# A change to a kernel

A Trainium2 kernel in raw Bass. Each change is traced through the code before it is run; then its result is given, and at the end why.

## The inputs

From the reference program:

~~~python
D_MODEL = 1024
BATCH = 1
SEQ = 512
DEPTH = 1
D_CONV = D_MODEL
CONV_WIDTH = 3
HEAD_DIM = 64
N_HEADS = D_MODEL // HEAD_DIM
N_KV_HEADS = N_HEADS // 8
GROUP = N_HEADS // N_KV_HEADS
WINDOW = 128
BLOCK = 128
N_BUCKETS = 32
MAX_DISTANCE = 128
D_FF = 4 * D_MODEL
EPS = 1e-6
NEG_INF = -1e30
Q_COLS = N_HEADS * HEAD_DIM
KV_COLS = N_KV_HEADS * HEAD_DIM
IN_COLS = 3 * D_CONV + Q_COLS + 2 * KV_COLS + 2 * D_MODEL
SPLITS = (D_CONV, 2 * D_CONV, 3 * D_CONV,
          3 * D_CONV + Q_COLS,
          3 * D_CONV + Q_COLS + KV_COLS,
          3 * D_CONV + Q_COLS + 2 * KV_COLS,
          3 * D_CONV + Q_COLS + 2 * KV_COLS + D_MODEL)
kernel_name = "hybrid_conv_swa_gated_block"
_drawn_inputs = setup_inputs
def setup_inputs(seed: int = 0) -> dict:
    key = jax.random.key(seed)
    ks = jax.random.split(key, 14)
    f32 = jnp.float32
    nrm = lambda k, shape, scale: jax.random.normal(k, shape, f32) * scale
    return {
        "x": nrm(ks[0], (BATCH, SEQ, D_MODEL), 1.0),
        "attn_norm_g": 1.0 + nrm(ks[1], (DEPTH, D_MODEL), 0.05),
        "w_in": nrm(ks[2], (DEPTH, D_MODEL, IN_COLS), D_MODEL ** -0.5),
        "conv_w": nrm(ks[3], (DEPTH, CONV_WIDTH, D_CONV), CONV_WIDTH ** -0.5),
        "w_conv_out": nrm(ks[4], (DEPTH, D_CONV, D_MODEL), D_CONV ** -0.5),
        "attn_sinks": nrm(ks[5], (DEPTH, N_HEADS), 0.5),
        "rel_bias": nrm(ks[6], (N_BUCKETS, N_HEADS), 0.5),
        "w_attn_out": nrm(ks[7], (DEPTH, Q_COLS, D_MODEL), Q_COLS ** -0.5),
        "w_o": nrm(ks[8], (DEPTH, D_MODEL, D_MODEL), D_MODEL ** -0.5),
        "mlp_norm_g": 1.0 + nrm(ks[9], (DEPTH, D_MODEL), 0.05),
        "w_up": nrm(ks[10], (DEPTH, D_MODEL, D_FF), D_MODEL ** -0.5),
        "w_down": nrm(ks[11], (DEPTH, D_FF, D_MODEL), D_FF ** -0.5),
        "final_norm_g": 1.0 + nrm(ks[12], (D_MODEL,), 0.05),
    }
def setup_inputs(seed=0):
    import zlib
    import numpy as np
    out = dict(_drawn_inputs(seed))
    spreads = {}
    factors = {'attn_sinks': 8.0}
    for name, (base, spread) in spreads.items():
        noise = np.random.default_rng([zlib.crc32(name.encode()), seed]).standard_normal(out[name].shape)
        drawn = base * np.exp(spread * noise) if base else spread * noise
        out[name] = __import__('jax').numpy.asarray(drawn.astype(out[name].dtype))
    for name, factor in factors.items():
        out[name] = (out[name] * factor).astype(out[name].dtype)
    return out
~~~

## The kernel

This version passes the check below. Parts that the changes do not touch are left out, as marked.

~~~python
from contextlib import ExitStack
import numpy as np
import concourse.bass as bass
from concourse import mybir
F32 = mybir.dt.float32
F32R = mybir.dt.float32r
ALU = mybir.AluOpType
ACT = mybir.ActivationFunctionType
P = 128
D = 1024
T = 512
KT = D // P
TB = T // P
HEADS, KV, HD = 16, 2, 64
# ... lines 15 to 17 left out
EPS, NEG = 1e-6, -1e30
SCALE = HD ** -0.5
# ... lines 20 to 22 left out
COL_GA = COL_GC + D
SC = 256
S_KV, S_Q = 0, 1
S_MIX = S_Q + 4
# ... lines 27 to 33 stand in the diff
    ratio = np.log(np.maximum(n, exact).astype(np.float32) / exact) / np.log(MAX_DIST / exact)
    large = np.minimum(exact + (ratio * (BUCKETS - exact)).astype(np.int32), BUCKETS - 1)
    return np.where(n < exact, n, large)
# ... lines 37 to 42 left out
def raw_slot(c):
# ... lines 44 to 47 left out
    if c < 2 * S_OUT:
        return (c - 2 * S_MIX) % 3
    return (0, 1, 3, 2)[(c - 2 * S_OUT) % 4]
def raw_uses(c):
# ... lines 52 to 66 stand in the diff
    def __init__(self, reg, first, end):
        self.reg, self.first, self.end = reg, first, end
def at(f, x, step, it):
    if isinstance(it, int):
        return f(x + step * it)
    v = [f(x + step * i) for i in range(it.first, it.end)]
    slope = v[1] - v[0]
    assert all(b - a == slope for a, b in zip(v, v[1:]))
    return it.reg * slope + (v[0] - slope * it.first)
def keys_of(n):
    return ((1,), P) if isinstance(n, int) and n == 0 else ((0, 1), 0)
def index(it):
    return it if isinstance(it, int) else it.reg
def first_of(it):
    return it if isinstance(it, int) else it.first
def build(nc, x, attn_norm_g, w_in, conv_w, w_conv_out, attn_sinks, rel_bias, w_attn_out, w_o,
          mlp_norm_g, w_up, w_down, final_norm_g, out):
    ctx = ExitStack()
    with ctx:
        base = -(-nc.sbuf_base // 64) * 64
        top = [base]
        def place(name, shape, dt=F32, offset=None):
            size = 4 * int(np.prod(shape[1:]))
            if offset is None:
# ... lines 91 to 96 stand in the diff
        qa_at = top[0]
# ... lines 98 to 104 stand in the diff
        khi = place("khi", [P, KV, T], F32R)
        vnat = place("vnat", [P, TB, KV * HD])
        xn = place("xn", [P, TB, D], offset=one_at)
        ysplit = place("ysplit", [P, 2, KT, T], F32R, offset=one_at)
        top[0] = max(top[0], one_at + 4 * 2 * KT * T)
        two_at = top[0]
        klo = place("klo", [P, KV, T], F32R)
        pr = place("pr", [P, 2, 4, 2 * P])
        pt = place("pt", [P, 2, 2, 4 * P], F32R)
        vs = place("vs", [P, 2, KV, 2, HD], F32R)
# ... lines 115 to 135 stand in the diff
        top_m = place("top_m", [P, 2, 4])
        neg_m = place("neg_m", [P, 2, 4])
        snk_d = place("snk_d", [P, 2, 4])
        den = place("den", [P, 2, 4])
        tot = place("tot", [P, 2, 4])
# ... lines 141 to 147 stand in the diff
        x_in = [sem(f"x_in{b}") for b in range(TB)]
        raw_in = [sem(f"raw_in{i}") for i in range(4)]
        rows_in, table_in, bias_out, bias_in, res_in, out_done = (
            sem(n) for n in ("rows_in", "table_in", "bias_out", "bias_in", "res_in", "out_done"))
        hi_ready, lo_ready, row_part = sem("hi_ready"), sem("lo_ready"), sem("row_part")
        half_ready = [sem(f"half_ready{j}") for j in range(2)]
        free_act = [sem(f"free_act{j}") for j in range(2)]
# ... lines 155 to 161 left out
        qk_ready, logits, shift_ready, exp_ready = (sem(n) for n in
                                                    ("qk_ready", "logits", "shift_ready", "exp_ready"))
        tot_ready, rec_ready, p_ready = sem("tot_ready"), sem("rec_ready"), sem("p_ready")
        t_ready, pt_hi, pt_ready, pv_ready, pv_out = (sem(n) for n in
                                                      ("t_ready", "pt_hi", "pt_ready", "pv_ready", "pv_out"))
        low_out = sem("low_out")
        sp_hi, sp_ready = sem("sp_hi"), sem("sp_ready")
# ... lines 169 to 180 stand in the diff
        def wait_apart(eng, s, value):
            wait(eng, s, value)
            if not isinstance(value, int):
                eng.sem_inc(passed, 1)
        def f32(ap):
# ... lines 186 to 191 stand in the diff
            def load_chunk(c, step, it, src):
                its = [it] if isinstance(it, int) else range(it.first, it.end)
                backs = [raw_back(c + step * i) for i in its]
                n = raw_slot(c + step * first_of(it))
                assert all(raw_slot(c + step * i) == n for i in its)
                if backs[0] is not None:
                    wait_apart(sp, lo_ready, at(lambda v: v - min(backs) + 1, c, step, it))
                dst = raw[n][:, :].rearrange("p (k n) -> p k n", k=src.shape[1])
                sp.dma_start(dst, src).then_inc(raw_in[n], 16)
            def load_t(s, step, it, w, col):
                v = w.rearrange("(k p) n -> p k n", p=P)
                for a in range(2):
                    load_chunk(2 * s + a, 2 * step, it, v[:, 4 * a:4 * a + 4, cols(col, SC)])
            def load_row(s, step, it, w, row_tile, col):
                v = w.rearrange("(k p) n -> p k n", p=P)
                for a in range(2):
                    load_chunk(2 * s + a, 2 * step, it, v[:, cols(row_tile + 2 * a, 2), col:col + 512])
# ... lines 209 to 225 left out
            with sp.Fori(0, 4) as n:
                it = Pass(n, 0, 4)
                load_t(S_OUT, 4, it, w_in, n * SC + COL_GC)
                load_t(S_OUT + 1, 4, it, w_conv_out, n * SC)
                load_t(S_OUT + 2, 4, it, w_in, n * SC + COL_GA)
# ... lines 231 to 245 stand in the diff
        @block.gpsimd
        def _(pool):
            g = nc.gpsimd
            g.memset(ident[:, :], 0.0).then_inc(ident_step, 1)
            g.memset(eps[:, :], EPS).then_inc(ident_step, 1)
# ... lines 251 to 268 left out
        def _(pe):
            mm = nc.tensor.matmul
            def transposed_strip(s, step, it, t, tstep, rhs, hooks={}, k_wait=None,
                                 bank_wait=None, by_chunk=False, swapped=False):
                first = first_of(it)
                w = wgt[weight_slot(s + step * first)][:, :, :].rearrange("p c (k n) -> p c k n", k=KT)
                quarters = [(j, e) for j in range(2) for e in range(2)]
                if by_chunk:
                    quarters = [(j, e) for e, j in quarters]
# ... lines 278 to 298 left out
            def row_strip(s, step, it, m, ch, kh, lhs, k_wait=None, hooks={}):
                w = wgt[weight_slot(s + step * first_of(it))][:, :, :].rearrange("p c (k n) -> p c k n", k=4)
                for b in range(TB):
                    acc = bank[4 + b if ch == 0 else b]
                    if kh == 0 and (not isinstance(m, int) or m > 0):
                        wait(pe, row_free, 8 * (m - 1) + (4 * ch + b + 1))
                    for kk in range(4):
                        k = 4 * kh + kk
                        if b == 0 and kk % 2 == 0:
                            wait(pe, lo_ready, at(lambda v: 2 * v + kk // 2 + 1, s, step, it))
                        if b == 0 and k_wait:
                            k_wait(k)
                        lh = lhs[:, 0, k, b * P:(b + 1) * P]
                        ll = lhs[:, 1, k, b * P:(b + 1) * P]
                        mm(acc[:, :], lh, w[:, 0, kk, :], start=(k == 0), stop=False)
                        mm(acc[:, :], ll, w[:, 0, kk, :], start=False, stop=False)
                        last = mm(acc[:, :], lh, w[:, 1, kk, :], start=False, stop=(k == KT - 1))
                        if k == KT - 1:
                            last.then_inc(row_ready, 1)
                        elif kk == 3 and b == TB - 1:
                            last.then_inc(row_part, 1)
                    for f in hooks.get(b, ()):
                        f()
# ... lines 322 to 406 left out
            def branch_group(it, hooks={}):
                transposed_strip(S_OUT, 4, it, 17, 4, h, hooks=hooks)
                transposed_strip(S_OUT + 1, 4, it, 18, 4, ysplit,
                                 k_wait=lambda k: pe.wait_ge(sp_ready, k // 4 + 1) if k % 4 == 0 else None)
                transposed_strip(S_OUT + 2, 4, it, 19, 4, h)
                transposed_strip(S_OUT + 3, 4, it, 20, 4, asplit,
                                 k_wait=lambda k: pe.wait_ge(sp_ready, k // 4 + 3) if k % 4 == 0 else None)
# ... lines 414 to 416 left out
            def residual_transposes(b, ch):
                pe.wait_ge(row_free, 4 * ch + b + 1)
                if ch == 0 and b == 0:
                    pe.wait_ge(row_free, TB)
                if ch == 1 and b == 0:
                    pe.wait_ge(h2_ready, 4)
                for f in range(4):
                    last = nc.tensor.transpose(bank[4 + f][:, b * P:(b + 1) * P],
                                               res[:, b, 512 * ch + f * P:512 * ch + (f + 1) * P], ident[:, :])
                last.then_inc(rt_ready, 1)
            def rt(b, ch):
                return lambda: residual_transposes(b, ch)
            row_strip(S_WO, 0, 0, 0, 0, 0, mix, k_wait=lambda k: pe.wait_ge(mix_ready, k + 1))
# ... lines 430 to 448 stand in the diff
            def slot_free(s, step, it):
# ... lines 450 to 462 stand in the diff
                    c, c1 = 2 * s + e, 2 * s1 + e
                    wait(act, raw_in[raw_slot(c1)], at(lambda v: 16 * raw_uses(v), c, 2 * step, it))
                    if e == 0:
                        slot_free(s - 2, step, it)
                    a(wgt[weight_slot(s1)][:, 0, 1024 * e:1024 * e + 1024], raw[raw_slot(c1)][:, :],
                      ACT.Copy).then_inc(hi_ready, 1)
            act.dma_start(prow[0:KT, :], attn_norm_g.rearrange("a (k p) -> (a k) p", p=P)).then_inc(rows_in, 16)
            act.dma_start(prow[KT:2 * KT, :], mlp_norm_g.rearrange("a (k p) -> (a k) p", p=P)).then_inc(rows_in, 16)
            act.dma_start(prow[2 * KT:5 * KT, :], conv_w.rearrange("a t (k p) -> (a t k) p", p=P)).then_inc(rows_in, 16)
            scratch = tz[:, :, :].rearrange("p a n -> p (a n)")[:, 0:D]
            act.wait_ge(ident_step, 2)
            a(rms[:, 0, 0:1], eps[:, :], ACT.Sqrt)
            for b in range(TB):
                act.wait_ge(x_in[b], 16)
                a(ta[:, :, :].rearrange("p a n -> p (a n)"), xn[:, b, :], ACT.Square,
                  accum_out=ssq[:, b:b + 1]).then_inc(sq_done, 1)
# ... lines 479 to 491 left out
            for kg in range(KV):
                for up in range(2):
                    a(khi[HD * up:HD * up + HD, kg, :], bank[1][HD * kg:HD * kg + HD, :], ACT.Copy,
                      scale=SCALE).then_inc(k_hi, 1)
# ... lines 496 to 600 left out
            def norm_hi(ch):
                act.wait_ge(rt_ready, TB * (ch + 1))
                for f in range(4):
                    k = 4 * ch + f
                    a(h[:, 0, k, :], bank[4 + f][:, :], ACT.Copy, scale=pcol[:, g2 + k:g2 + k + 1]).then_inc(h2_hi, 1)
# ... lines 606 to 660 stand in the diff
            def lo_chunks(s, step=0, it=0, chunks=(0, 1)):
                s1 = s + step * first_of(it)
                for e in chunks:
                    wait(dve, hi_ready, at(lambda w: 2 * w + e + 1, s, step, it))
                    w = wgt[weight_slot(s1)]
                    v.tensor_tensor(w[:, 1, 1024 * e:1024 * e + 1024], raw[raw_slot(2 * s1 + e)][:, :],
                                    f32(w[:, 0, 1024 * e:1024 * e + 1024]), ALU.subtract).then_inc(lo_ready, 1)
# ... lines 668 to 683 left out
            for kg in range(KV):
                src = slice(HD * kg, HD * kg + HD)
# ... lines 686 to 843 left out
            def norm_lo(ch):
                for f in range(4):
                    k = 4 * ch + f
                    dve.wait_ge(h2_hi, k + 1)
                    v.scalar_tensor_tensor(out=h[:, 1, k, :], in0=bank[4 + f][:, :], scalar=pcol[:, g2 + k:g2 + k + 1],
                                           in1=f32(h[:, 0, k, :]), op0=ALU.mult, op1=ALU.subtract).then_inc(h2_ready, 1)
            def add_mixers(ch):
                for b in range(TB):
# ... lines 852 to 912 stand in the diff
    import concourse.bacc as bacc
    from concourse.bass_utils import run_bass_kernel_spmd
# ... lines 915 to 926 left out
~~~

## The check

Each version is built for the chip and then run in the instruction-level simulator with its race detector on. The run must end, and the outputs must be finite and agree with the reference within bounds. A version can fail by a data race, a semaphore race, a deadlock, NaN or inf, wrong values, a read of memory that it has not written, or a refusal by the build. The simulator fills memory that was never written with NaN and refuses most reads of bytes that still belong to an earlier tile.

## Change 1, to the kernel above

~~~diff
--- before.py
+++ after.py
@@ -27,7 +27,14 @@
 S_OUT = S_MIX + 3 * 4
 S_WO = S_OUT + 4 * 4
 S_MLP = S_WO + 4
-STRIPS = S_MLP + 8 * 4
+QUARTERS = 4
+UPS = 4
+PRODUCTS = ("M1", "N2", "M6", "M5", "M7", "M3", "N4")
+M1, N2, M6, M5, M7, M3, N4 = range(7)
+PER_QUARTER = UPS + 7
+SPLITS_AHEAD = 4
+S_SLOT = (0, 1, 2, 3, 0, 1, 2)
+DRAINS = 7
 def t5_bucket(dist):
     n = np.maximum(dist, 0)
     exact = BUCKETS // 2
@@ -52,15 +59,23 @@
     return sum(raw_slot(x) == raw_slot(c) for x in range(c + 1))
 def raw_back(c):
     return next((d for d in range(1, c + 1) if raw_slot(c - d) == raw_slot(c)), None)
-KINDS = (["kv"] + ["q"] * 4 + ["c", "x", "b"] * 4 + ["gc", "co", "ga", "ao"] * 4 + ["up"] * 16)
+KINDS = (["kv"] + ["q"] * 4 + ["c", "x", "b"] * 4 + ["gc", "co", "ga", "ao"] * 4)
 FREES = {"kv": "AD", "q": "AD", "c": "AA", "x": "DD", "b": "DD", "gc": "AA", "co": "DD", "ga": "AA",
-         "ao": "DD", "up": "AA"}
-def row_matrix(s):
-    if S_WO <= s < S_MLP:
-        return 0
-    return (s - S_MLP) // 8 + 1 if s >= S_MLP and (s - S_MLP) % 8 >= 4 else None
+         "ao": "DD"}
 def transposed_before(s):
-    return sum(row_matrix(x) is None for x in range(s))
+    return min(s, S_WO)
+def raw_homes(q):
+    at = {"u0": 0, "u1": 1, "u2": 2, "u3": 3, "B11": 4, "B12": 5, "B22": 6, "B21": 7}
+    for _ in range(q):
+        at = {"u0": at["u3"], "u1": at["B11"], "u2": at["B21"], "u3": at["u1"],
+              "B11": at["u0"], "B12": at["B12"], "B22": at["B22"], "B21": at["u2"]}
+    at["T1"], at["T2"], at["T4"], at["T3"] = at["u0"], at["u1"], at["u2"], at["B12"]
+    return at
+MOVING = ("B11", "B21", "T2", "T1", "T3", "B22", "T4")
+LOADS = ("u0", "u1", "u2", "u3", "B11", "B12", "B22", "B21")
+def loads_into(q, name):
+    home = raw_homes(q)[name]
+    return sum(raw_homes(i)[x] == home for i in range(q + 1) for x in LOADS)
 def frees(engine, half, t):
     return sum(FREES[KINDS[x]][half] == engine for x in range(t + 1))
 class Pass:
@@ -91,6 +106,7 @@
                 offset = top[0]
                 top[0] = -(-(offset + size) // 64) * 64
             return nc.alloc_sbuf_tensor_at(name, shape, dt, offset=offset)
+        ring_at = top[0]
         raw = [place(f"raw{i}", [P, 1024]) for i in range(4)]
         wgt = [place(f"wgt{i}", [P, 2, 2048], F32R) for i in range(3)]
         h = place("h", [P, 2, KT, T], F32R)
@@ -98,7 +114,7 @@
         qa = place("qa", [P, KT, T])
         y = place("y", [P, KT, T])
         mix = place("mix", [P, 2, KT, T], F32R, offset=qa_at)
-        hid = place("hid", [P, 2, KT, T], F32R, offset=qa_at)
+        hid = place("hid", [P, KT, T], offset=qa_at)
         one_at = top[0]
         bias = place("bias", [P, HEADS, 2 * P])
         qs = place("qs", [P, KT, 2, P], F32R)
@@ -115,21 +131,37 @@
         pv_low = place("pv_low", [HD, T])
         asplit = place("asplit", [P, 2, KT, T], F32R, offset=two_at)
         res = place("res", [P, TB, D], offset=two_at)
-        gfin = place("gfin", [P, D], offset=two_at + 4 * TB * D)
+        slot_at = [qa_at + 4 * KT * T, qa_at + 6 * KT * T, two_at + 4 * TB * D, two_at + 4 * TB * D + 2 * KT * T]
+        s_sum_tile = [place(f"s_sum_tile{i}", [P, 4, 2 * P], offset=o + 2 * 4 * 4 * P) for i, o in enumerate(slot_at)]
+        s_hi_tile = [place(f"s_hi_tile{i}", [P, 4, 2 * P], F32R, offset=o) for i, o in enumerate(slot_at)]
+        s_lo_tile = [place(f"s_lo_tile{i}", [P, 4, 2 * P], F32R, offset=o + 2 * 4 * 4 * P) for i, o in enumerate(slot_at)]
         top[0] = max(top[0], two_at + 4 * 2 * KT * T)
         ta = place("ta", [P, 2, T])
+        tz_at = top[0]
         tz = place("tz", [P, 2, T + 2])
+        rbc = place("rbc", [P, TB, P], offset=tz_at + 4 * T)
+        ty_at = top[0]
         ty = place("ty", [P, 2, T])
+        gfin = place("gfin", [P, D], offset=ty_at)
+        BUF = 4 * 2048
+        home_at = [one_at, one_at + 2 * BUF, ring_at + 4 * BUF, ring_at + 6 * BUF,
+                   ring_at, ring_at + BUF, ring_at + 2 * BUF, ring_at + 3 * BUF]
+        high_at = [one_at + BUF, one_at + 3 * BUF, ring_at + 5 * BUF, ring_at + 7 * BUF]
+        home_raw = [place(f"home_raw{i}", [P, 2048], offset=o) for i, o in enumerate(home_at)]
+        home_lo = [place(f"home_lo{i}", [P, 2048], F32R, offset=o) for i, o in enumerate(home_at)]
+        high = [place(f"high{i}", [P, 2048], F32R, offset=o) for i, o in enumerate(high_at)]
         ident = place("ident", [P, P])
-        prow = place("prow", [5 * KT, P])
         pcol = place("pcol", [P, 5 * KT])
         rbt = place("rbt", [HEADS, BUCKETS])
+        rrow_at = top[0]
+        prow = place("prow", [5 * KT, P])
         ext = place("ext", [HEADS, 3 * P])
+        rrow = place("rrow", [P, T], offset=rrow_at)
         sink = place("sink", [P, HEADS])
         eps = place("eps", [P, 1])
         ssq = place("ssq", [P, TB])
         rms = place("rms", [P, 2, TB])
-        ss2 = place("ss2", [P, TB])
+        ss2 = place("ss2", [P, 3, TB])
         rr2 = place("rr2", [P, 2, TB])
         ss3 = place("ss3", [P, 2, TB])
         rms3 = place("rms3", [P, 3, TB])
@@ -141,7 +173,10 @@
         rec = place("rec", [P, 2, 4])
         g1, g2 = 0, KT
         bias_rows = nc.dram_tensor("bias_rows", (HEADS, 3 * P), F32)
-        bank = [ctx.enter_context(nc.psum_tensor(f"bank{i}", [P, T], F32)) for i in range(8)]
+        pair = [ctx.enter_context(nc.psum_tensor(f"pair{i}", [P, 2, T], F32)) for i in range(4)]
+        bank = [pair[i // 2][:, i % 2, :] for i in range(8)]
+        R_CHAIN, R_FIVE, R_TWO = 1, 2, 3
+        REGION = {M1: R_CHAIN, N2: R_TWO, M6: R_CHAIN, M5: R_FIVE, M7: R_CHAIN, M3: R_FIVE, N4: R_CHAIN}
         B_SC, B_PT, B_PV, B_VT = 2, 4, 6, 7
         def sem(name):
             return ctx.enter_context(nc.semaphore(name))
@@ -169,12 +204,18 @@
         mix_f, mix_hi, mix_ready = sem("mix_f"), sem("mix_hi"), sem("mix_ready")
         row_ready, row_free = sem("row_ready"), sem("row_free")
         rt_ready, h2_hi, h2_ready = sem("rt_ready"), sem("h2_hi"), sem("h2_ready")
-        ss2_ready, rr2_step = sem("ss2_ready"), sem("rr2_step")
-        sqr, hid_hi, hid_ready = sem("sqr"), sem("hid_hi"), sem("hid_ready")
+        ss2_ready, rr2_step, rbc_ready = sem("ss2_ready"), sem("rr2_step"), sem("rbc_ready")
+        rrow_t, rrow_ready = sem("rrow_t"), sem("rrow_ready")
+        home_in = [sem(f"home_in{i}") for i in range(8)]
+        m_hi, m_lo, t_sum = sem("m_hi"), sem("m_lo"), sem("t_sum")
+        up_done = [sem(f"up_done{j}") for j in range(2)]
+        relu_done = [sem(f"relu_done{j}") for j in range(2)]
+        squared, s_sum, s_hi, s_lo = sem("squared"), sem("s_sum"), sem("s_hi"), sem("s_lo")
+        prod, drained, gfin_in = sem("prod"), sem("drained"), sem("gfin_in")
         passed = sem("passed")
         root_done, root3_part, root3_done = sem("root_done"), sem("root3_part"), sem("root3_done")
         ss3_ready, gained, fin_step = sem("ss3_ready"), sem("gained"), sem("fin_step")
-        out_left, out_right = sem("out_left"), sem("out_right")
+        out_early, out_late = sem("out_early"), sem("out_late")
         def wait(eng, s, value):
             if not isinstance(value, int) or value > 0:
                 eng.wait_ge(s, value)
@@ -186,6 +227,17 @@
             return ap.bitcast(F32)
         def cols(start, size):
             return bass.ds(start, size)
+        def wait_used(eng, n):
+            if n >= 0:
+                q, i = divmod(n, PER_QUARTER)
+                if i < UPS:
+                    eng.wait_ge(up_done[1], UPS * q + i + 1)
+                else:
+                    eng.wait_ge(prod, 14 * q + 2 * (i - UPS) + 2)
+        def corner(i, j):
+            return res[:, 2 * i:2 * i + 2, 512 * j:512 * j + 512]
+        def early(b):
+            return 0 if b < 2 else 1
         block = ctx.enter_context(nc.Block())
         @block.sync
         def _(sp):
@@ -231,15 +283,49 @@
                 load_t(S_OUT + 3, 4, it, w_attn_out, n * SC)
             for i in range(4):
                 load_row(S_WO + i, 0, 0, w_o, 4 * (i % 2), 512 * (i // 2))
-            with sp.Fori(0, 4) as i:
-                it = Pass(i, 0, 4)
-                for u in range(4):
-                    load_t(S_MLP + u, 8, it, w_up, i * D + SC * u)
-                for u in range(4):
-                    load_row(S_MLP + 4 + u, 8, it, w_down, i * KT + 4 * (u % 2), 512 * (u // 2))
+            def load_up(q, u):
+                home = raw_homes(q)[f"u{u}"]
+                src = w_up.rearrange("(k p) n -> p k n", p=P)[:, :, cols(q * D + SC * u, SC)]
+                sp.dma_start(home_raw[home][:, :].rearrange("p (k n) -> p k n", k=KT), src).then_inc(home_in[home], 16)
+            def load_down(q, kh, nh):
+                home = raw_homes(q)[f"B{kh + 1}{nh + 1}"]
+                src = w_down.rearrange("(k p) n -> p k n", p=P)[:, cols(q * KT + 4 * kh, 4), 512 * nh:512 * nh + 512]
+                sp.dma_start(home_raw[home][:, :].rearrange("p (k n) -> p k n", k=4), src).then_inc(home_in[home], 16)
+            sp.wait_ge(half_ready[1], transposed_before(S_OUT + 13) + 1)
+            load_up(0, 0)
+            load_up(0, 1)
+            sp.wait_ge(row_part, 1)
+            load_up(0, 2)
+            sp.wait_ge(row_part, 2)
+            load_up(0, 3)
+            sp.wait_ge(lo_ready, 2 * S_MLP)
+            load_down(0, 0, 0)
+            load_down(0, 0, 1)
+            sp.wait_ge(row_ready, 8)
+            load_down(0, 1, 1)
+            load_down(0, 1, 0)
+            for q in range(1, QUARTERS):
+                n = PER_QUARTER * (q - 1) + UPS
+                wait_used(sp, n - 1)
+                load_up(q, 0)
+                wait_used(sp, n + M1)
+                load_up(q, 1)
+                wait_used(sp, n + N2)
+                load_up(q, 2)
+                wait_used(sp, n + M6)
+                load_up(q, 3)
+                wait_used(sp, n + M5)
+                load_down(q, 0, 0)
+                wait_used(sp, n + M7)
+                load_down(q, 0, 1)
+                wait_used(sp, n + M3)
+                load_down(q, 1, 1)
+                wait_used(sp, n + N4)
+                load_down(q, 1, 0)
+            sp.dma_start(gfin[:, :], bass.AP(final_norm_g.tensor, 0, [[0, P], [1, D]])).then_inc(gfin_in, 16)
             for b in range(TB):
-                for ch in range(2):
-                    sp.wait_ge((out_left, out_right)[ch], b + 1)
+                for ch in (early(b), 1 - early(b)):
+                    sp.wait_ge(out_early if ch == early(b) else out_late, b + 1)
                     sp.dma_start(out[b * P:(b + 1) * P, 512 * ch:512 * ch + 512],
                                  res[:, b, 512 * ch:512 * ch + 512]).then_inc(out_done, 16)
             sp.wait_ge(out_done, 16 * 2 * TB)
@@ -430,19 +516,72 @@
             row_strip(S_WO + 1, 0, 0, 0, 0, 1, mix, k_wait=lambda k: pe.wait_ge(mix_ready, k + 1))
             row_strip(S_WO + 2, 0, 0, 0, 1, 0, mix, hooks={1: [rt(0, 0), rt(1, 0)], 2: [rt(2, 0), rt(3, 0)]})
             row_strip(S_WO + 3, 0, 0, 0, 1, 1, mix, hooks={1: [rt(0, 1)], 2: [rt(1, 1)], 3: [rt(2, 1)]})
-            def mlp_quarter(it, hooks={}):
-                for u in range(4):
-                    transposed_strip(S_MLP + u, 8, it, 33 + u, 4, h, hooks=hooks if u == 0 else {},
-                                     by_chunk=isinstance(it, int) and u == 0,
-                                     k_wait=lambda k: pe.wait_ge(h2_ready, k + 1) if u == 0 else None,
-                                     bank_wait=lambda j: pe.wait_ge(row_free, index(it) * 8 + (5 + j))
-                                     if u == 0 else None)
-                for u in range(4):
-                    row_strip(S_MLP + 4 + u, 8, it, index(it) + 1, u // 2, u % 2, hid,
-                              k_wait=lambda k: pe.wait_ge(hid_ready, index(it) * 8 + (k + 1)) if u < 2 else None)
-            mlp_quarter(0, {0: [rt(3, 1)]})
-            with pe.Fori(1, 4) as i:
-                mlp_quarter(Pass(i, 1, 4))
+            def row_transposes():
+                pe.wait_ge(rbc_ready, 1)
+                pe.wait_ge(h2_ready, KT)
+                for b in range(TB):
+                    last = nc.tensor.transpose(bank[7][:, b * P:(b + 1) * P], rbc[:, b, :], ident[:, :])
+                last.then_inc(rrow_t, 1)
+            def up_strip(q, u):
+                n = PER_QUARTER * q + u
+                whi = high[n % SPLITS_AHEAD][:, :].rearrange("p (k n) -> p k n", k=KT)
+                wlo = home_lo[raw_homes(q)[f"u{u}"]][:, :].rearrange("p (k n) -> p k n", k=KT)
+                pe.wait_ge(m_lo, n + 1)
+                first = n == 0
+                quarters = [(j, e) for e in range(2) for j in range(2)] if first else \
+                    [(j, e) for j in range(2) for e in range(2)]
+                for at_, (j, e) in enumerate(quarters):
+                    if e == 0 and first:
+                        pe.wait_ge(row_free, 5 + j)
+                    elif e == 0:
+                        pe.wait_ge(relu_done[j], UPS * q + u)
+                    for k in range(4 * e, 4 * e + 4):
+                        if first and j == 0:
+                            pe.wait_ge(h2_ready, k + 1)
+                        wh, wl = whi[:, k, j * P:(j + 1) * P], wlo[:, k, j * P:(j + 1) * P]
+                        mm(bank[j], wh, h[:, 0, k, :], start=(k == 0), stop=False)
+                        mm(bank[j], wh, h[:, 1, k, :], start=False, stop=False)
+                        last = mm(bank[j], wl, h[:, 0, k, :], start=False, stop=(k == KT - 1))
+                    if e == 1:
+                        last.then_inc(up_done[j], 1)
+                    if first and at_ == 0:
+                        residual_transposes(3, 1)
+                    if first and at_ == 2:
+                        row_transposes()
+            def product(q, i, fresh):
+                n = PER_QUARTER * q + UPS + i
+                slot = S_SLOT[i]
+                thi = high[n % SPLITS_AHEAD][:, :].rearrange("p (k n) -> p k n", k=4)
+                tlo = home_lo[raw_homes(q)[MOVING[i]]][:, :].rearrange("p (k n) -> p k n", k=4)
+                pe.wait_ge(m_lo, n + 1)
+                pe.wait_ge(s_lo, 7 * q + i + 1)
+                for b in range(2):
+                    acc = pair[REGION[i]][:, b, :]
+                    for k in range(4):
+                        sh, sl = s_hi_tile[slot][:, k, b * P:(b + 1) * P], s_lo_tile[slot][:, k, b * P:(b + 1) * P]
+                        mm(acc, sh, thi[:, k, :], start=(fresh and k == 0), stop=False, skip_group_check=not fresh)
+                        mm(acc, sl, thi[:, k, :], start=False, stop=False, skip_group_check=not fresh)
+                        last = mm(acc, sh, tlo[:, k, :], start=False, stop=(k == 3), skip_group_check=not fresh)
+                    last.then_inc(prod, 1)
+            for q in range(QUARTERS):
+                for u in range(UPS):
+                    up_strip(q, u)
+                if q == 0:
+                    pe.wait_ge(row_free, 2 * TB)
+                    pe.wait_ge(rrow_ready, 1)
+                wait(pe, drained, DRAINS * q)
+                more = 1 if q == QUARTERS - 1 else 0
+                product(q, M1, True)
+                product(q, N2, q == 0)
+                pe.wait_ge(drained, DRAINS * q + 1)
+                product(q, M6, False)
+                product(q, M5, True)
+                pe.wait_ge(drained, DRAINS * q + 2 + more)
+                product(q, M7, False)
+                pe.wait_ge(drained, DRAINS * q + 3 + more)
+                product(q, M3, False)
+                pe.wait_ge(drained, DRAINS * q + 5 + more)
+                product(q, N4, True)
         @block.scalar
         def _(act):
             a = nc.scalar.activation
@@ -450,13 +589,12 @@
                 s1 = s + step * first_of(it)
                 if s1 < 0:
                     return
-                m = row_matrix(s1)
-                if m is None:
+                if s1 < S_WO:
                     wait(act, half_ready[1], at(lambda v: transposed_before(v) + 1, s, step, it))
                 elif (s1 - S_WO) % 2 == 0:
-                    wait(act, row_part, at(lambda v: 2 * row_matrix(v) + (v - S_WO) % 4 // 2 + 1, s, step, it))
+                    act.wait_ge(row_part, (s1 - S_WO) // 2 + 1)
                 else:
-                    wait(act, row_ready, at(lambda v: 8 * row_matrix(v) + 4 * ((v - S_WO) % 4 // 2) + 4, s, step, it))
+                    act.wait_ge(row_ready, 4 * ((s1 - S_WO) // 2) + 4)
             def hi_chunks(s, step=0, it=0, chunks=(0, 1)):
                 s1 = s + step * first_of(it)
                 for e in chunks:
@@ -606,55 +744,109 @@
             hi_chunks(S_WO + 1)
             act.wait_ge(half_ready[1], transposed_before(S_WO))
             act.dma_start(res[:, :, :], x.rearrange("(b p) n -> p b n", p=P)).then_inc(res_in, 16)
-            act.dma_start(gfin[:, :], bass.AP(final_norm_g.tensor, 0, [[0, P], [1, D]])).then_inc(res_in, 16)
             hi_chunks(S_WO + 2)
             hi_chunks(S_WO + 3)
             norm_hi(0)
-            hi_chunks(S_MLP)
+            def high_part(n):
+                q, i = divmod(n, PER_QUARTER)
+                name = f"u{i}" if i < UPS else MOVING[i - UPS]
+                home = raw_homes(q)[name]
+                if name[0] == "T":
+                    act.wait_ge(t_sum, 4 * q + ("T1", "T2", "T3", "T4").index(name) + 1)
+                else:
+                    act.wait_ge(home_in[home], 16 * loads_into(q, name))
+                if n < SPLITS_AHEAD:
+                    wait(act, row_part, n - 1)
+                wait_used(act, n - SPLITS_AHEAD)
+                a(high[n % SPLITS_AHEAD][:, :], home_raw[home][:, :], ACT.Copy).then_inc(m_hi, 1)
+            high_part(0)
+            high_part(1)
+            def square_part(ch, b):
+                act.wait_ge(row_free, 4 * ch + b + 1)
+                if 4 * ch + b:
+                    act.wait_ge(ss2_ready, 4 * ch + b)
+                a(scratch[:, 0:512], res[:, b, 512 * ch:512 * ch + 512], ACT.Square,
+                  accum_out=ss2[:, ch, b:b + 1]).then_inc(ss2_ready, 1)
+            for ch in range(2):
+                for b in range(TB):
+                    square_part(ch, b)
+            act.wait_ge(rr2_step, 1)
+            a(rr2[:, 0, :], ss2[:, 2, :], ACT.Sqrt, bias=eps[:, :], scale=1.0 / D).then_inc(rr2_step, 1)
             norm_hi(1)
-            def mlp_quarter(it, first=False, last=False):
-                for u in range(4):
-                    hi_chunks(S_MLP + u + 1, 8, it)
-                    for j in range(2):
-                        act.wait_ge(half_ready[j], at(lambda v: v + 1, 33 + u, 4, it))
-                        a(ta[:, j, :], bank[j][:, :], ACT.Relu).then_inc(free_act[j], 1)
-                        act.wait_ge(sqr, index(it) * 8 + (2 * u + j + 1))
-                        a(hid[:, 0, 2 * u + j, :], ty[:, j, :], ACT.Copy).then_inc(hid_hi, 1)
-                    if first and u == 0:
-                        for b in range(TB):
-                            act.wait_ge(ss2_ready, b) if b else None
-                            a(scratch, res[:, b, :], ACT.Square, accum_out=ss2[:, b:b + 1]).then_inc(ss2_ready, 1)
-                for u in range(4):
-                    if not (last and u == 3):
-                        hi_chunks(S_MLP + u + 5, 8, it)
-                    if last and u == 1:
-                        for b in range(TB):
-                            act.wait_ge(row_free, 8 * 4 + b + 1)
-                            if b:
-                                act.wait_ge(ss3_ready, b)
-                            a(scratch[:, 0:512], res[:, b, 0:512], ACT.Square,
-                              accum_out=ss3[:, 0, b:b + 1]).then_inc(ss3_ready, 1)
-                        act.wait_ge(ss3_ready, TB)
-                        a(rms3[:, 0, :], ss3[:, 0, :], ACT.Identity, bias=eps[:, :],
-                          scale=1.0 / D).then_inc(root3_part, 1)
-                    if last and u == 3:
-                        act.wait_ge(root3_part, 1)
-                        for b in range(TB):
-                            act.wait_ge(row_free, 8 * 4 + 4 + b + 1)
-                            act.wait_ge(ss3_ready, TB + b)
-                            a(scratch[:, 0:512], res[:, b, 512:D], ACT.Square,
-                              accum_out=ss3[:, 1, b:b + 1]).then_inc(ss3_ready, 1)
-                            act.wait_ge(ss3_ready, TB + b + 1)
-                            a(rms3[:, 1, b:b + 1], ss3[:, 1, b:b + 1], ACT.Sqrt, bias=rms3[:, 0, b:b + 1],
-                              scale=1.0 / D).then_inc(root3_done, 1)
-                            act.wait_ge(gained, b + 1)
-                            act.wait_ge(fin_step, b + 1)
-                            a(res[:, b, 0:512], res[:, b, 0:512], ACT.Copy,
-                              scale=rms3[:, 2, b:b + 1]).then_inc(out_left, 1)
-            mlp_quarter(0, first=True)
-            with act.Fori(1, 3) as i:
-                mlp_quarter(Pass(i, 1, 3))
-            mlp_quarter(3, last=True)
+            act.wait_ge(rrow_t, 1)
+            a(rrow[:, :], bank[7], ACT.Copy).then_inc(rrow_ready, 1)
+            def square(q, u, j):
+                act.wait_ge(relu_done[j], UPS * q + u + 1)
+                if u + j == 0:
+                    wait(act, s_lo, 7 * q)
+                a(hid[:, 2 * u + j, :], ta[:, j, :], ACT.Square).then_inc(squared, 1)
+            def a_part(i, j):
+                return hid[:, 4 * j:4 * j + 4, 2 * P * i:2 * P * i + 2 * P]
+            def s_high(q, i):
+                slot = S_SLOT[i]
+                src = {M1: a_part(0, 0), N2: a_part(0, 1), M6: s_sum_tile[2], M5: s_sum_tile[3],
+                       M7: a_part(1, 0), M3: a_part(0, 1), N4: a_part(1, 1)}[i]
+                if i in (M1, N2, N4):
+                    act.wait_ge(squared, 8 * q + (4 if i == M1 else 8))
+                else:
+                    act.wait_ge(s_sum, 4 * q + {M7: 1, M6: 2, M5: 3, M3: 4}[i])
+                if i >= M7:
+                    act.wait_ge(prod, 14 * q + 2 * (i - 4) + 2)
+                elif q:
+                    act.wait_ge(prod, 14 * (q - 1) + {M1: 2 * M7, N2: 2 * M3, M6: 2 * N4, M5: 2 * M5}[i] + 2)
+                a(s_hi_tile[slot][:, :, :], src[:, :, :], ACT.Copy, scale=-1.0 if i == M1 else 1.0).then_inc(s_hi, 1)
+            for q in range(QUARTERS):
+                n = PER_QUARTER * q
+                high_part(n + 2)
+                square(q, 0, 0)
+                square(q, 0, 1)
+                high_part(n + 3)
+                high_part(n + UPS + M1)
+                square(q, 1, 0)
+                square(q, 1, 1)
+                s_high(q, M1)
+                square(q, 2, 0)
+                square(q, 2, 1)
+                high_part(n + UPS + N2)
+                high_part(n + UPS + M6)
+                square(q, 3, 0)
+                square(q, 3, 1)
+                s_high(q, N2)
+                s_high(q, M6)
+                high_part(n + UPS + M5)
+                s_high(q, M5)
+                high_part(n + UPS + M7)
+                s_high(q, M7)
+                high_part(n + UPS + M3)
+                s_high(q, M3)
+                high_part(n + UPS + N4)
+                s_high(q, N4)
+                if q < QUARTERS - 1:
+                    high_part(n + PER_QUARTER)
+                    high_part(n + PER_QUARTER + 1)
+            def sum_squares(b, ch, part):
+                a(scratch[:, 0:512], res[:, b, 512 * ch:512 * ch + 512], ACT.Square,
+                  accum_out=ss3[:, part, b:b + 1]).then_inc(ss3_ready, 1)
+            for b in range(TB):
+                act.wait_ge(drained, DRAINS * 3 + (2 if b < 2 else 5))
+                if b:
+                    act.wait_ge(ss3_ready, b)
+                sum_squares(b, early(b), 0)
+            act.wait_ge(ss3_ready, TB)
+            a(rms3[:, 0, :], ss3[:, 0, :], ACT.Identity, bias=eps[:, :], scale=1.0 / D).then_inc(root3_part, 1)
+            act.wait_ge(root3_part, 1)
+            for b in range(TB):
+                act.wait_ge(drained, DRAINS * 3 + (7 if b < 2 else 6 + b))
+                act.wait_ge(ss3_ready, TB + b)
+                sum_squares(b, 1 - early(b), 1)
+                act.wait_ge(ss3_ready, TB + b + 1)
+                a(rms3[:, 1, b:b + 1], ss3[:, 1, b:b + 1], ACT.Sqrt, bias=rms3[:, 0, b:b + 1],
+                  scale=1.0 / D).then_inc(root3_done, 1)
+                act.wait_ge(gained, b + 1)
+                act.wait_ge(fin_step, b + 1)
+                ch = early(b)
+                a(res[:, b, 512 * ch:512 * ch + 512], res[:, b, 512 * ch:512 * ch + 512], ACT.Copy,
+                  scale=rms3[:, 2, b:b + 1]).then_inc(out_early, 1)
         @block.vector
         def _(dve):
             v = nc.vector
@@ -852,61 +1044,156 @@
                     dve.wait_ge(row_ready, 4 * ch + b + 1)
                     r = res[:, b, 512 * ch:512 * ch + 512]
                     v.tensor_tensor(r, bank[4 + b if ch == 0 else b][:, :], r, ALU.add).then_inc(row_free, 1)
+            def low_part(n):
+                q, i = divmod(n, PER_QUARTER)
+                home = raw_homes(q)[f"u{i}" if i < UPS else MOVING[i - UPS]]
+                dve.wait_ge(m_hi, n + 1)
+                v.tensor_tensor(home_lo[home][:, :], home_raw[home][:, :], f32(high[n % SPLITS_AHEAD][:, :]),
+                                ALU.subtract).then_inc(m_lo, 1)
             lo_chunks(S_WO + 1)
-            dve.wait_ge(res_in, 32)
+            dve.wait_ge(res_in, 16)
             lo_chunks(S_WO + 2)
             add_mixers(0)
             lo_chunks(S_WO + 3)
             norm_lo(0)
-            lo_chunks(S_MLP)
+            low_part(0)
+            low_part(1)
             add_mixers(1)
+            dve.wait_ge(ss2_ready, 2 * TB)
+            v.tensor_tensor(ss2[:, 2, :], ss2[:, 0, :], ss2[:, 1, :], ALU.add).then_inc(rr2_step, 1)
+            dve.wait_ge(rr2_step, 2)
+            v.reciprocal(rr2[:, 1, :], rr2[:, 0, :]).then_inc(rr2_step, 1)
+            dve.wait_ge(rr2_step, 3)
+            v.tensor_copy(rbc[:, :, :], rr2[:, 1, :].rearrange("p (b n) -> p b n", n=1).to_broadcast([P, TB, P])
+                          ).then_inc(rbc_ready, 1)
             norm_lo(1)
-            def add_mlp(i, ch, b):
-                wait(dve, row_ready, i * 8 + (8 + 4 * ch + b + 1))
-                r = res[:, b, 512 * ch:512 * ch + 512]
-                v.scalar_tensor_tensor(out=r, in0=bank[4 + b if ch == 0 else b][:, :], scalar=rr2[:, 1, b:b + 1],
-                                       in1=r, op0=ALU.mult, op1=ALU.add).then_inc(row_free, 1)
+            dve.wait_ge(rrow_ready, 1)
+            def relu(q, u, j):
+                n = 8 * q + 2 * u + j
+                dve.wait_ge(up_done[j], UPS * q + u + 1)
+                if n >= 2:
+                    dve.wait_ge(squared, n - 1)
+                v.scalar_tensor_tensor(out=ta[:, j, :], in0=bank[j], scalar=0.0, in1=rrow[:, :], op0=ALU.max,
+                                       op1=ALU.mult).then_inc(relu_done[j], 1)
+            def a_part(i, j):
+                return hid[:, 4 * j:4 * j + 4, 2 * P * i:2 * P * i + 2 * P]
+            def s_low(q, i):
+                slot = S_SLOT[i]
+                dve.wait_ge(s_hi, 7 * q + i + 1)
+                if i == M1:
+                    v.scalar_tensor_tensor(out=s_lo_tile[slot][:, :, :], in0=a_part(0, 0), scalar=-1.0,
+                                           in1=f32(s_hi_tile[slot][:, :, :]), op0=ALU.mult,
+                                           op1=ALU.subtract).then_inc(s_lo, 1)
+                    return
+                src = {N2: a_part(0, 1), M6: s_sum_tile[2], M5: s_sum_tile[3],
+                       M7: a_part(1, 0), M3: a_part(0, 1), N4: a_part(1, 1)}[i]
+                v.tensor_tensor(s_lo_tile[slot][:, :, :], src[:, :, :], f32(s_hi_tile[slot][:, :, :]),
+                                ALU.subtract).then_inc(s_lo, 1)
+            def in_home(q, name):
+                dve.wait_ge(home_in[raw_homes(q)[name]], 16 * loads_into(q, name))
+                return home_raw[raw_homes(q)[name]][:, :]
+            def sum_of(q, name):
+                return home_raw[raw_homes(q)[name]][:, :]
+            def drain(q, k, corner_, region, op, after):
+                dve.wait_ge(prod, 14 * q + 2 * after + 2)
+                wait(dve, drained, DRAINS * q + k)
+                v.tensor_tensor(corner_, corner_, pair[region][:, :, :], op).then_inc(drained, 1)
             def final_norm(b):
                 dve.wait_ge(root3_done, b + 1)
                 v.reciprocal(rms3[:, 2, b:b + 1], rms3[:, 1, b:b + 1]).then_inc(fin_step, 1)
                 dve.wait_ge(fin_step, b + 1)
-                r = res[:, b, 512:D]
-                v.scalar_tensor_tensor(out=r, in0=r, scalar=rms3[:, 2, b:b + 1], in1=gfin[:, 512:D],
-                                       op0=ALU.mult, op1=ALU.mult).then_inc(out_right, 1)
-            def mlp_quarter(it, first=False, last=False):
-                i = index(it)
-                for u in range(4):
-                    lo_chunks(S_MLP + u + 1, 8, it)
-                    for j in range(2):
-                        dve.wait_ge(free_act[j], at(lambda w: frees("A", j, w), 33 + u, 4, it))
-                        v.tensor_tensor(ty[:, j, :], ta[:, j, :], ta[:, j, :], ALU.mult).then_inc(sqr, 1)
-                        wait(dve, sqr, i * 8 + (2 * u + j + 1))
-                        wait(dve, hid_hi, i * 8 + (2 * u + j + 1))
-                        v.tensor_tensor(hid[:, 1, 2 * u + j, :], ty[:, j, :], f32(hid[:, 0, 2 * u + j, :]),
-                                        ALU.subtract).then_inc(hid_ready, 1)
-                    if first and u == 0:
-                        dve.wait_ge(ss2_ready, TB)
-                        v.tensor_scalar(rr2[:, 0, :], ss2[:, :], 1.0 / D, EPS, ALU.mult, ALU.add).then_inc(rr2_step, 1)
-                        dve.wait_ge(rr2_step, 1)
-                        v.reciprocal(rr2[:, 1, :], rr2[:, 0, :]).then_inc(rr2_step, 1)
-                        dve.wait_ge(rr2_step, 2)
-                for u in range(4):
-                    if not (last and u == 3):
-                        lo_chunks(S_MLP + u + 5, 8, it)
-                    if last and u == 2:
-                        for b in range(TB):
-                            dve.wait_ge(ss3_ready, b + 1)
-                            r = res[:, b, 0:512]
-                            v.tensor_tensor(r, r, gfin[:, 0:512], ALU.mult).then_inc(gained, 1)
-                    if u % 2 == 1:
-                        for b in range(TB):
-                            add_mlp(i, u // 2, b)
-                            if last and u == 3:
-                                final_norm(b)
-            mlp_quarter(0, first=True)
-            with dve.Fori(1, 3) as i:
-                mlp_quarter(Pass(i, 1, 3))
-            mlp_quarter(3, last=True)
+                ch = 1 - early(b)
+                r = res[:, b, 512 * ch:512 * ch + 512]
+                v.scalar_tensor_tensor(out=r, in0=r, scalar=rms3[:, 2, b:b + 1], in1=gfin[:, 512 * ch:512 * ch + 512],
+                                       op0=ALU.mult, op1=ALU.mult).then_inc(out_late, 1)
+            def gain(b):
+                dve.wait_ge(ss3_ready, b + 1)
+                ch = early(b)
+                r = res[:, b, 512 * ch:512 * ch + 512]
+                v.tensor_tensor(r, r, gfin[:, 512 * ch:512 * ch + 512], ALU.mult).then_inc(gained, 1)
+            for q in range(QUARTERS):
+                n = PER_QUARTER * q
+                last = q == QUARTERS - 1
+                if q:
+                    drain(q - 1, 6, corner(1, 0), R_CHAIN, ALU.add, N4)
+                low_part(n + 2)
+                relu(q, 0, 0)
+                relu(q, 0, 1)
+                low_part(n + 3)
+                b11 = in_home(q, "B11")
+                wait_used(dve, n)
+                v.tensor_tensor(sum_of(q, "T1"), b11, in_home(q, "B12"), ALU.add).then_inc(t_sum, 1)
+                low_part(n + UPS + M1)
+                relu(q, 1, 0)
+                relu(q, 1, 1)
+                b22 = in_home(q, "B22")
+                wait_used(dve, n + 1)
+                dve.wait_ge(t_sum, 4 * q + 1)
+                v.tensor_tensor(sum_of(q, "T2"), sum_of(q, "T1"), b22, ALU.add).then_inc(t_sum, 1)
+                v.tensor_tensor(sum_of(q, "T3"), sum_of(q, "T3"), b22, ALU.add).then_inc(t_sum, 1)
+                dve.wait_ge(squared, 8 * q + 4)
+                v.tensor_tensor(a_part(1, 0), a_part(1, 0), a_part(0, 0), ALU.subtract).then_inc(s_sum, 1)
+                s_low(q, M1)
+                relu(q, 2, 0)
+                relu(q, 2, 1)
+                b21 = in_home(q, "B21")
+                wait_used(dve, n + 2)
+                dve.wait_ge(t_sum, 4 * q + 2)
+                v.tensor_tensor(sum_of(q, "T4"), sum_of(q, "T2"), b21, ALU.add).then_inc(t_sum, 1)
+                low_part(n + UPS + N2)
+                low_part(n + UPS + M6)
+                relu(q, 3, 0)
+                relu(q, 3, 1)
+                s_low(q, N2)
+                dve.wait_ge(squared, 8 * q + 8)
+                dve.wait_ge(s_sum, 4 * q + 1)
+                if q:
+                    wait_used(dve, n - PER_QUARTER + UPS + N4)
+                v.tensor_tensor(s_sum_tile[2][:, :, :], a_part(1, 1), a_part(1, 0), ALU.subtract).then_inc(s_sum, 1)
+                if q:
+                    wait_used(dve, n - PER_QUARTER + UPS + M5)
+                dve.wait_ge(s_sum, 4 * q + 2)
+                v.tensor_tensor(s_sum_tile[3][:, :, :], a_part(0, 0), s_sum_tile[2][:, :, :],
+                                ALU.subtract).then_inc(s_sum, 1)
+                dve.wait_ge(s_hi, 7 * q + N2 + 1)
+                v.tensor_tensor(a_part(0, 1), a_part(0, 1), s_sum_tile[2][:, :, :], ALU.subtract).then_inc(s_sum, 1)
+                s_low(q, M6)
+                drain(q, 0, corner(0, 0), R_CHAIN, ALU.subtract, M1)
+                low_part(n + UPS + M5)
+                s_low(q, M5)
+                if last:
+                    dve.wait_ge(prod, 14 * q + 2 * N2 + 2)
+                    dve.wait_ge(drained, DRAINS * q + 1)
+                    v.tensor_tensor(corner(0, 0), corner(0, 0), pair[R_TWO][:, :, :], ALU.add).then_inc(drained, 1)
+                more = 1 if last else 0
+                low_part(n + UPS + M7)
+                s_low(q, M7)
+                drain(q, 1 + more, corner(0, 1), R_CHAIN, ALU.add, M6)
+                low_part(n + UPS + M3)
+                s_low(q, M3)
+                drain(q, 2 + more, corner(1, 1), R_FIVE, ALU.add, M5)
+                low_part(n + UPS + N4)
+                s_low(q, N4)
+                drain(q, 3 + more, corner(1, 1), R_CHAIN, ALU.add, M7)
+                drain(q, 4 + more, corner(1, 0), R_CHAIN, ALU.subtract, M7)
+                if not last:
+                    low_part(n + PER_QUARTER)
+                if last:
+                    dve.wait_ge(gfin_in, 16)
+                    for b in range(TB):
+                        gain(b)
+                drain(q, 5 + more, corner(0, 1), R_FIVE, ALU.add, M3)
+                if not last:
+                    low_part(n + PER_QUARTER + 1)
+            for b in range(2):
+                final_norm(b)
+            for b in range(2):
+                dve.wait_ge(prod, 14 * (QUARTERS - 1) + 2 * N4 + b + 1)
+                dve.wait_ge(drained, DRAINS * QUARTERS + b)
+                r = res[:, 2 + b, 0:512]
+                v.tensor_tensor(r, r, pair[R_CHAIN][:, b, :], ALU.add).then_inc(drained, 1)
+            for b in range(2, TB):
+                final_norm(b)
 INPUTS = ["x", "attn_norm_g", "w_in", "conv_w", "w_conv_out", "attn_sinks", "rel_bias", "w_attn_out", "w_o",
           "mlp_norm_g", "w_up", "w_down", "final_norm_g"]
 def kernel(**inputs):
~~~

### Trace

1. The hunks, in order.
- Constants: `STRIPS` goes; `M1..N4`, `PER_QUARTER = 11`, `S_SLOT` arrive.
- Helpers: `KINDS` loses its 16 "up" entries; `transposed_before` becomes `min(s, S_WO)`; `raw_homes`, `MOVING`, `loads_into` are new.
- SBUF: `ring_at`; `hid` halves to 16 KiB; `s_hi_tile`, `s_lo_tile`, `s_sum_tile` in four slots; `rbc` in `tz`, `gfin` on `ty`, `rrow` on `prow`+`ext`; eight homes and four `high` buffers over `ysplit`, `raw`, `wgt`; `ss2` grows.
- PSUM: four two-bank `pair` tensors, `bank` as views.
- Semaphores: `home_in`, `m_hi`, `m_lo`, `t_sum`, `s_sum`, `s_hi`, `s_lo`, `prod`, `drained` and others.
- SP, PE, ACT and DVE: the MLP becomes seven block products per quarter, with a new epilogue.

2. Algebra. Does the seven-product form give AB? `M1` is -A11·B11 (`scale=-1.0`). With U = A22-A21+A11, the chain after `M6` adds U(B11+B12+B22). `M5` is (A21-A22)(B11+B12), `M7` adds (A21-A11)(B12+B22), `M3` adds (A12-U)B22, `N4` is A22·(B11+B12+B22+B21).
- corner(0,1): chain after M6, plus M5+M3, leaves A11B12+A12B22.
- corner(1,1): M5 plus chain after M7 leaves A21B12+A22B22.
- corner(1,0): minus chain, which is A22(B11+B12+B22)-A21B11, plus N4, leaves A21B11+A22B21.
- corner(0,0): subtract M1, and `N2` = A12·B21 stays in `R_TWO` over the four quarters and is added once at the end.
All four corners are correct.

3. Normalisation. The old code scaled the product of relu² and `w_down` by 1/(ms+eps). Now `relu` multiplies by `rrow` = 1/sqrt(ms+eps) before `ACT.Square`, which gives the same factor. `rbc` repeats a token's value along the free axis; its transpose puts token values along the columns of `bank[7]` on every partition. Correct.

4. Bytes. `BUF` is 8192; the ring is raw 4×4096 (BUF 0,1) plus wgt 3×16384 (BUF 2 to 7). Homes 4,5 are raw; 6,7 are wgt0; home2/high2 wgt1; home3/high3 wgt2; home0, high0, home1, high1 fill the 32 KiB of `ysplit`. `rrow` needs 2048 = 512 (`prow`) + 1536 (`ext`). `rbc` is tz bytes 2048 to 4096, while the new squares use `scratch[:, 0:512]`, bytes 0 to 2048. Slots 0,1 fill qa_at+16 KiB to +32 KiB, above `hid`; slots 2,3 lie above `res` in 32 KiB. No growth of note.

5. First loads. Does home0 overwrite live `ysplit`? The wait is `half_ready[1]` for strip S_OUT+13, its last reader. Raw homes wait `lo_ready, 2 * S_MLP` = 74, two per strip for 37 strips. wgt0 waits `row_ready, 8`. Home2 waits only `row_part, 1` (end of S_WO), home3 `row_part, 2` (end of S_WO+2). That needs S_WO in wgt1, S_WO+2 in wgt2 and the odd ones in wgt0. `weight_slot` is left out. `load_t(S_OUT, 4, ...)` loops with period 4 and `slot_free(s - 2, ...)` admit such a map (odd strips sharing one slot), and rule out plain s%3; the rest cannot be settled.

6. Home rotation. For q=1: u0=3, u1=4, u2=7, u3=1, B11=0, B12=5, B22=6, B21=2: a permutation, so `loads_into` is q+1 and waits are 16, 32, 48, 64. Each reload waits for the last product on that home: u0 over old u3 after its strip (`up_done[1]` ≥ 4), u1 over B11 after M1, u2 over B21 after N2, u3 over T2 after M6, B11 over T1 after M5, B12 over T3 after M7, B22 after M3, B21 over T4 after N4. Is any raw still wanted after `low_part` overwrites it? T1 reads B11 before `low_part` of M1; T4 reads B21 and T2 before those of N2 and M6; T2 and T3 read B22 before that of M3. Closed.

7. T buffers. T1 goes into u0 behind `wait_used(dve, n)`, T2 into u1 behind n+1, T4 into u2 behind n+2. The Trainium skill's VectorE page warns that back-to-back read-after-write on that engine is stale without a semaphore; `t_sum, 4 * q + 1` and `4 * q + 2` stand before T2 and T4, and `s_sum`, `drained` guard the other chains. `high_part` takes T2 at 4q+2, in the order of increments.

8. s_low of M6 overwrites the sum it shares bytes with: both further readers of `s_sum_tile[2]` (s_sum 3 and 4) stand before it in DVE's code, but no wait on those two stands between. In q≥1 slot 0 waits M7, slot 1 M3, slot 2 N4, slot 3 M5 of the quarter before; within a quarter M7, M3, N4 wait M1, N2, M6. The DVE sums into slots 2 and 3 have `wait_used` on N4 and M5. a_part(0,1) is changed after `s_hi` of N2 and its own s_low. The next `hid` write waits `s_lo, 7q`. Otherwise closed.

9. PSUM. Up strips use banks 0,1; first they wait `row_free` 5 and 6, then `relu_done[j]`. Bank 7 holds the row transposes until `rrow_ready`, which PE awaits before any product. N2 starts only at q=0, and no other start touches banks 6,7 afterwards, so its written bits stand. Drains of a middle quarter, q=1: M1→8, M6→9, M5→10, M7→11,12, M3→13, N4→14. PE waits 8 before M6, 9 before M7, 10 before M3, 12 before N4. For q=3 the extra N2 drain shifts them: 22, 23, 24, 25, 26, 27, 28; PE waits 22, 24, 25, 27. Each accumulator in `R_CHAIN` and `R_FIVE` is read before it is extended. The last adds read bank 2 after `prod` 55 while bank 3 is written: other bank. `tensor_tensor` has one PSUM input, which is legal.

10. Deadlock. At the start PE needs low_part(0), which needs only home0; `add_mixers(1)` follows, then rt(3,1) runs inside up_strip(0,0) after `at_ == 0`, before the k≥4 terms need `h2_ready` 5 to 8. `row_transposes` waits `rbc_ready`, issued before `norm_lo(1)`. DVE waits `rrow_ready` before its first relu; ACT supplies it after `norm_hi(1)`. Later, high of M7 needs M1, of M3 needs N2, of N4 needs M6; M6 needs drain 0, whose DVE predecessors need only s_high up to M6. Next-quarter parts 0 and 1 need M5 and M7. ACT and DVE list the parts in the same order, so `m_hi` and `m_lo` count correctly. No cycle.

11. Epilogue. ACT takes rows 0,1 left half at drained 23 and rows 2,3 right half at 26, matching M1+N2 and M5+M7. Late halves wait 28, 29, 30. `gain` follows `ss3_ready` and `gfin_in`; `final_norm` follows `root3_done`; the DMA takes `out_early` and `out_late` at b+1. `gfin` loads after N4 of q=2, long after the last use of `ty`. `res_in` falls from 32 to 16 with its one remaining DMA.

12. Weighing. No fault follows from the printed lines. The riskiest access is the DMA into home2 over wgt1, ordered by `sp.wait_ge(row_part, 1)`; it rests on the unseen slot map, and a wrong map would be a race. Among visible accesses the shared accumulators are the most delicate, closed by `pe.wait_ge(drained, DRAINS * q + 2 + more)` and its siblings. The forecast is a pass.

Verdict before the run: it passes the check (chance of passing: 83 in 100).

### Result

The version passed the check. It also gave the right result on a Trainium2 chip.

## Why change 1 passed

A near version failed with a data race:

~~~text
PsumBankConflict: PSUM bank conflict (core 0): Activation READ(pair3) and the earlier PE WRITE(pair3) both use PSUM bank 7, partitions 0-31, and nothing orders them: the earlier instruction is PE instruction #2177 and engine Activation is only synchronized with PE instructions through #2161.
Prior Instruction I-2000 :  PE Matmult out=[dt.float32@pair3_set+896:[[1024, 128], [1, 128]]] in=[dt.float32@ident_111_set:[[128, 128], [1, 128]], dt.float32@rbc_88_set+384:[[512, 128], [1, 128]]] start_tensor_calc=True stop_tensor_calc=True is_transpose=True tile_size=(128, 128) tile_position=(0, 0)  update:S[rrow_t]++1
[cut]
~~~

From that version to this one:

~~~diff
--- before.py
+++ after.py
@@ -519,4 +519,5 @@
             def row_transposes():
                 pe.wait_ge(rbc_ready, 1)
+                pe.wait_ge(h2_ready, KT)
                 for b in range(TB):
                     last = nc.tensor.transpose(bank[7][:, b * P:(b + 1) * P], rbc[:, b, :], ident[:, :])
@@ -546,5 +547,5 @@
                     if first and at_ == 0:
                         residual_transposes(3, 1)
-                    if first and at_ == 1:
+                    if first and at_ == 2:
                         row_transposes()
             def product(q, i, fresh):
~~~

The delicate place is bank 7, which has two uses close together. `residual_transposes` fills `bank[4 + f]`, `norm_hi(1)` on ScalarE and `norm_lo(1)` on VectorE read it, and `row_transposes` then overwrites `bank[7]`.

In the near version the only wait in `row_transposes` was `rbc_ready`, which VectorE raises before `norm_lo(1)`, and which waits for nothing in `norm_hi(1)`, so it orders neither of those two reads of bank 7. The message fits by count: if #2161 is the last transpose of `residual_transposes(3, 1)`, the 12 matmuls of quarter (1,0) and four row transposes give #2177. ScalarE's `rt_ready` wait of 8 reaches only #2161. The reader is `norm_hi(1)` at `f` = 3: the read in `norm_hi(0)` is ordered by the `h2_ready` waits of quarter (0,0), and the copy into `rrow` waits `rrow_t`.

This version adds `pe.wait_ge(h2_ready, KT)`. `h2_ready` reaches 8 only when `norm_lo(1)` has finished, and each of its steps waited `h2_hi`, so both engines' reads are done. Moving the hook to `at_ == 2` gives the same order, since quarter (0,1) already waits `h2_ready` up to 8; either edit alone should suffice (not run). The deciding rule is the Trainium skill's PSUM page: different engines must be ordered by bank and quadrant. The message enforces it.

The trace in hindsight. The forecast was right. The algebra, home rotation and drain counts of steps 2, 6 and 9 recount correctly and support the pass. The riskiest PSUM handover was left out: step 9 protects bank 7 only after the row transposes, and step 10 names `rbc_ready` for `row_transposes` without `pe.wait_ge(h2_ready, KT)`. Step 12 ranked home2 first instead. Step 5 rested on the left-out `weight_slot`; the passing run settles that doubt for the simulator, and the chip run gave the right result.

To carry over. When a change puts a new PE write into a PSUM bank that ScalarE and VectorE have just been reading, check that PE waits on a semaphore raised after the last of those reads; a semaphore for the new operand's readiness that is raised before those reads, such as `rbc_ready`, does not cover the bank.
